# Modulated two-layer network: retention, gated convolutional feed-forward, bidirectional linear recurrence

A Trainium2 kernel in Tile, and a series of changes to it. Each change is traced through the code, then its result is given.

`make_plan` puts the weight matrices into one stream of 128 x 128 blocks, sixteen to a piece, with modulation ("ada") pieces set between them. `load_pieces` brings the pieces, other than the `k` ones, by DMA into four slots of tag `raw`; `prep_units` splits eight blocks at a time into float32r high and low parts, and `mm3` adds three products in PSUM. Modulation pieces other than those of `k` and `g1` queue their products in `adaq`; `tick`, called between matrix products, runs a few of these, the deferred work in `bg`, and timed calls such as `total`, `down` and `up`, which fill `self.mod`. `load_pieces` also runs every queued entry of a piece four or more places back before it loads the next one. Tile orders the engines by the accesses in the order in which the code makes them, and `need` ticks until a modulation group is done.

## The inputs

The reference program's inputs, by name, type and shape:

~~~text
x: float32 [1, 256, 1024]
c: float32 [1, 1024]
ctx: float32 [1, 256, 1024]
c_ctx: float32 [1024]
ada_w: float32 [2, 1024, 6144]
ada_b: float32 [2, 6144]
norm_mix: float32 [2, 1024]
norm_ffn: float32 [2, 1024]
ffn_w_up: float32 [2, 1024, 5632]
ffn_conv_w: float32 [2, 3, 5632]
ffn_conv_b: float32 [2, 5632]
ffn_w_down: float32 [2, 2816, 1024]
ret_w_in: float32 [1, 1024, 6144]
ret_logit_decay: float32 [1, 2, 4]
ret_gn: float32 [1, 2048]
ret_w_out: float32 [1, 2048, 1024]
lru_w_in: float32 [1, 1024, 2560]
lru_conv_w: float32 [1, 4, 1280]
lru_conv_b: float32 [1, 1280]
lru_gate_w: float32 [1, 2, 2, 8, 160, 160]
lru_gate_b: float32 [1, 2, 2, 1280]
lru_lambda: float32 [1, 2, 1280]
lru_w_out: float32 [1, 1280, 1024]
na_w_qkv: float32 [0, 1024, 3072]
na_rpb: float32 [0, 16, 15, 31]
na_w_out: float32 [0, 1024, 1024]
final_norm: float32 [1024]
~~~

## The kernel

This version passes the check below. Parts that the changes do not touch are left out, as marked.

~~~python
from collections import deque
from contextlib import ExitStack
import concourse.bass as bass
import concourse.tile as tile
from concourse import mybir
F32 = mybir.dt.float32
F32R = mybir.dt.float32r
AF = mybir.ActivationFunctionType
ALU = mybir.AluOpType
P = 128
D = 1024
KD = D // P
NT = 512
NS = 256
HEADS = 4
DV = 512
FF = 2816
FCH = FF // P
FA = FCH // 2
W = 1280
WCH = W // P
LBS = 160
EPS = 1e-6
UNIT = 1024
PIECE = 2048
GRID_W = 64
PAR = {}
NPAR = 0
# ... lines 29 to 35 left out
CST = {}
NCST = 0
# ... lines 38 to 41 left out
def gate_ks(c):
    base, r = c // 5 * 5, c % 5
    return [base + k for k in range(max(r - 1, 0), min(r + 1, 4) + 1)]
def qk_cols(h):
    return [2 * h, 2 * h + 1, 8 + 2 * h, 8 + 2 * h + 1]
ADA_GROUPS = {"g1": (0, [4, 5]), "f0": (0, [6, 7, 8, 9, 10, 11]), "l1": (1, [0, 1, 2, 3, 4, 5]),
              "f1": (1, [6, 7, 8, 9, 10, 11])}
LRU_SEQ = [t if len(t) == 1 else (t[0], *map(int, t[1:])) for t in """
x4 y0 y1 x5 g00 g01 x6 g10 g11 s
y2 g20 x7 g21 y3 g30 x8 g31 s
y4 g40 x9 g41 y5 g50 g51 s
y6 g60 y7 g61 g70 g71 s
g80 g81 y8 g90 g91 y9 s""".split()]
def make_plan():
    blocks, marks = [], {}
    def mat(name, ks, cs, kouter=False):
        ks, cs = list(ks), list(cs)
        blocks.extend((name, k, c) for k in ks for c in cs) if kouter else \
            blocks.extend((name, k, c) for c in cs for k in ks)
    def ada(name, at, step=16):
        bs = ADA_GROUPS[name][1]
        for i in range(2 * len(bs)):
            marks.setdefault((at + step * i) // 16 * 16, []).append((name, i // 2, i % 2))
    marks[0] = [("k", 0, 0)]
    marks[16] = [("k", k, 0) for k in (1, 2)]
    marks[32] = [("k", k, 0) for k in (3, 4, 5)]
    marks[48] = [("k", k, 0) for k in (6, 7)]
    ada("g1", 64)
    ada("f0", 128, 24)
    def out(h):
        mat("ret_out", range(4 * h, 4 * h + 4), range(KD))
    for h in range(HEADS):
        if h == 0:
            mat("ret_in", range(KD), qk_cols(0) + [32, 33], True)
            mat("ret_in", range(KD), [34])
        else:
            mat("ret_in", range(KD), qk_cols(h))
            if h < 3:
                out(h - 1)
            mat("ret_in", range(KD), [32 + 4 * h])
        mat("ret_in", range(KD), range(16 + 4 * h, 20 + 4 * h), True)
        mat("ret_in", range(KD), range(32 + 4 * h + (3 if h == 0 else 1), 36 + 4 * h))
    out(2)
    out(3)
    def ffn(layer):
        up, down = f"up{layer}", f"down{layer}"
        if layer == 0:
            ada("l1", len(blocks) + 64, 16)
            ada("f1", len(blocks) + 256, 16)
        for part in range(2):
            ms = list(range(part * FA, part * FA + FA))
            if part == 0:
                mat(up, range(KD), (0, FCH, 1, 1 + FCH), True)
                ms = ms[2:]
            for m in ms:
                mat(up, range(KD), (m, m + FCH))
            if layer == 0 or part == 1:
                mat(down, range(part * FA, part * FA + FA) if layer == 0 else range(FCH), range(KD))
    ffn(0)
    mat("lru_in", range(KD), range(WCH, WCH + 4), True)
# ... lines 102 to 110 left out
    ffn(1)
    assert len(blocks) % 8 == 0
    pieces = []
    for i in range(0, len(blocks), 16):
        pieces.extend(("ada",) + m for m in marks.get(i, []))
        pieces.append(("blk", i))
    assert sum(p[0] == "ada" for p in pieces) == 48
    return blocks, pieces
BLOCKS, PIECES = make_plan()
WBUFS = 5
class Net:
    def __init__(self, ctx, tc, wpk, xt, cv, par, cst, out):
        self.tc, self.nc, self.out = tc, tc.nc, out
        self.d_w, self.d_x, self.d_c, self.d_par, self.d_cst = wpk, xt, cv, par, cst
        self.cp = ctx.enter_context(tc.tile_pool(name="cp", bufs=1))
        self.wp = ctx.enter_context(tc.tile_pool(name="wp", bufs=WBUFS))
        self.gp = ctx.enter_context(tc.tile_pool(name="gp", bufs=1))
        self.pp = ctx.enter_context(tc.tile_pool(name="pp", bufs=8, space=bass.MemoryType.PSUM))
# ... lines 129 to 132 left out
        self.held, self.ahead, self.spread = None, 0, False
        self.piece_of = {p[1] // 16: i for i, p in enumerate(PIECES) if p[0] == "blk"}
        self.bg, self.lagq, self.due, self.now = deque(), deque(), [], 0
        self.ada_ps, self.ada_acc, self.adaq, self.ada_rate = {}, {}, deque(), 4
        self.ada_done = set()
    def slot(self, shape=None, dt=F32, name="t"):
        self.uid += 1
        return self.gp.tile(shape or [P, NT], dt, tag="s", name=f"{name}_{self.uid}", bufs=self.nslot)
    def ps(self, shape=None, name="ps"):
        self.uid += 1
        return self.pp.tile(shape or [P, NT], F32, tag="ps", name=f"{name}_{self.uid}")
    def const(self, shape, dt=F32, name="c"):
        self.uid += 1
        return self.cp.tile(shape, dt, tag=f"{name}_{self.uid}", name=f"{name}_{self.uid}")
    def pc(self, name, i=0, n=1):
        o = PAR[name][0] + i
        return self.par[:, o:o + n]
    def cc(self, name, a=0, n=None):
        w = CST[name][1]
        return self.cst[name][:, a:w if n is None else a + n]
    def defer(self, *fns):
        self.bg.extend(fns)
    def after(self, n, fn):
        self.due.append((self.now + n, fn))
    def lag(self, fn):
        self.lagq.append(fn)
        if len(self.lagq) > 1:
            self.lagq.popleft()()
    def sync(self):
        while self.lagq:
            self.lagq.popleft()()
    def tick(self, n=1):
        self.now += 1
        self.sync()
        ready = [f for t, f in self.due if t <= self.now]
        self.due = [(t, f) for t, f in self.due if t > self.now]
        for f in ready:
            f()
        for _ in range(min(self.ada_rate, len(self.adaq))):
            self.adaq.popleft()[1]()
        for _ in range(min(n, len(self.bg))):
            self.bg.popleft()()
    def flush(self):
        while self.bg:
            self.bg.popleft()()
        self.sync()
    def load_pieces(self, upto):
        while self.npiece <= min(upto, len(PIECES) - 1):
            i = self.npiece
            if PIECES[i][:2] == ("ada", "k"):
                self.raw[i] = [self.slot(name="ak") for _ in range(4)]
                for j, r in enumerate(self.raw[i]):
                    self.nc.sync.dma_start(r, self.d_w[i, :, j * NT:(j + 1) * NT])
                self.npiece += 1
                continue
            while self.adaq and self.adaq[0][0] <= i - 4:
                self.adaq.popleft()[1]()
            n = PIECE if PIECES[i][0] == "ada" else min(PIECE, (len(BLOCKS) - PIECES[i][1]) * P)
            r = self.wp.tile([P, PIECE], F32, tag="raw", name=f"raw{i}", bufs=4)
            self.nc.sync.dma_start(r[:, :n], self.d_w[i, :, :n])
            self.raw[i] = r
            self.npiece += 1
    def prep_units(self, upto):
        first = (self.pos - 1) // 8 if self.held is None else self.held // 8
        last = min(len(BLOCKS) // 8 - 1, max(first, 0) + WBUFS - 1)
        while self.nunit <= min(upto + 1, last):
            u = self.nunit
            pi = self.piece_of[u // 2]
            self.pass_ada(pi)
            self.load_pieces(pi + 1)
            r = self.raw[pi][:, (u % 2) * UNIT:(u % 2 + 1) * UNIT]
            hi = self.wp.tile([P, UNIT], F32R, tag="whi", name=f"whi{u}")
            if self.spread and u % 3 == 1:
                self.nc.gpsimd.tensor_copy(hi, r)
            else:
                self.nc.scalar.copy(hi, r)
            self.units[u] = (r, hi)
            self.nunit += 1
        while self.nlo <= min(upto, last):
            r, hi = self.units[self.nlo]
            lo = self.wp.tile([P, UNIT], F32R, tag="wlo", name=f"wlo{self.nlo}")
# ... lines 214 to 216 left out
    def blk(self, key, n=1):
        b = self.pos
        for q in range(n):
            assert BLOCKS[b + q] == (key[0], key[1], key[2] + q), (BLOCKS[b + q], key)
        self.pos += n
        u = b // 8
        self.prep_units(u + self.ahead)
        hi, lo = self.units[u]
        o = (b % 8) * P
        return hi[:, o:o + n * P], lo[:, o:o + n * P]
    def mm3(self, ps, w, x, start, stop):
        mm = self.nc.tensor.matmul
        mm(ps, w[0], x[0], start=start, stop=False)
        mm(ps, w[0], x[1], start=False, stop=False)
        mm(ps, w[1], x[0], start=False, stop=stop)
    def gemm(self, name, ks, c, rhs, n):
        ps = self.ps()
        ws = {}
        for part in range(len(rhs(ks[0]))):
            for i, k in enumerate(ks):
                if part == 0:
                    ws[k] = self.blk((name, k, c))
                o, x = rhs(k)[part]
                self.mm3(ps[:, o:o + x[0].shape[-1]], ws[k], x, i == 0, i == len(ks) - 1)
        return ps
    def blocks(self, name, ks, cs, kouter=False):
        ks, cs = list(ks), list(cs)
        self.held = self.pos
        return [(k, c) for k in ks for c in cs] if kouter else [(k, c) for c in cs for k in ks]
    def split(self, src, hi, lo):
        self.nc.scalar.copy(hi, src)
        self.lag(lambda: self.nc.vector.tensor_tensor(lo, src, hi.bitcast(F32), ALU.subtract))
    def pass_ada(self, pi):
        while self.npast < pi:
            p = PIECES[self.npast]
            if p[0] == "ada" and p[1] != "k":
                self.ada_piece(self.npast)
            self.npast += 1
    def ada_piece(self, pi):
        _, name, i, half = PIECES[pi]
        layer, bs = ADA_GROUPS[name]
        self.load_pieces(pi + 1)
        r = self.raw[pi]
        nc = self.nc
        first, last = (i, half) == (0, 0), (i, half) == (len(bs) - 1, 1)
        if first:
            self.ada_ps[name] = self.ps(name="ada")
        ps = self.ada_ps[name]
        if name == "g1":
            for j in range(4):
                nc.tensor.matmul(ps[32 * j:32 * j + 32, :], self.strip[:, half * 4 + j, 30 - 2 * i:62 - 2 * i],
                                 r[:, j * 512:(j + 1) * 512], start=first, stop=last, tile_position=(0, 32 * j))
        else:
            if half == 0:
                self.ada_acc[pi] = [self.slot(name="ada") for _ in range(2)]
            acc = self.ada_acc[pi - half] if half == 0 else self.ada_acc[self.ada_prev]
            self.ada_prev = pi
            def product(s, j):
                w, cs = r[:, j * 512:(j + 1) * 512], self.strip[:, half * 4 + j, 30 + s:31 + s]
                if (half, j) == (0, 0):
                    nc.scalar.mul(acc[s], w, cs)
                else:
                    t = self.slot(name="adap")
                    nc.scalar.mul(t, w, cs)
                    nc.gpsimd.tensor_tensor(acc[s], acc[s], t, ALU.add)
            self.adaq.extend((pi, lambda s=s, j=j: product(s, j)) for j in range(4) for s in range(2))
            def total():
                for s in range(2):
                    j = (2 * i + s) % 4
                    nc.tensor.matmul(ps[32 * j:32 * j + 32, :], self.onehot[:, 30 - 2 * i - s:62 - 2 * i - s], acc[s],
                                     start=i < 2, stop=i >= len(bs) - 2, tile_position=(0, 32 * j))
            if half:
                self.adaq.append((pi, lambda: self.after(5, total)))
        if last:
            rows = self.slot(name="adarow")
            def down():
                self.nc.scalar.copy(rows, ps)
            def up():
                self.ada_done.add(name)
                p2 = self.ps([P, 4, 24], name="adat")
                for q in range(4):
                    self.nc.tensor.matmul(p2[:, q, :], rows[:, q * P:(q + 1) * P], self.cc("sel"),
                                          start=True, stop=True)
                for i, b in enumerate(bs):
                    for s in range(2):
                        self.nc.vector.tensor_tensor(self.mod[layer][:, 4 * b:4 * b + 4, s], p2[:, :, 2 * i + s],
                                                     self.pc("ada_b", 48 * layer + 4 * b, 4), ALU.add)
            n = 0 if name == "g1" else 5
            self.adaq.append((pi, lambda: (self.after(n + 1, down), self.after(n + 3, up))))
    def need(self, name):
        while name not in self.ada_done:
            print("NEED", name, len(self.adaq), self.due, self.pos)
            self.tick()
    def ada_k(self, k):
        nc = self.nc
        r = self.raw[PIECES.index(("ada", "k", k, 0))]
        ps = self.ps(name="adak")
        for t in range(KD):
            j = t % 4
            nc.tensor.matmul(ps[32 * j:32 * j + 32, :2 * P], self.strip[:, t, 30:62],
                             r[t // 2][:, t % 2 * 2 * P:(t % 2 + 1) * 2 * P], start=t < 4, stop=t >= 4, tile_position=(0, 32 * j))
        rows = self.slot([P, 2 * P], name="krow")
        nc.scalar.copy(rows, ps[:, :2 * P])
        return rows
    def ada_k2(self, k, rows, a):
        nc = self.nc
        p2 = self.ps([P, 4], name="adat")
        for q in range(2):
            nc.tensor.matmul(p2[:, 2 * q:2 * q + 2], rows[:, q * P:(q + 1) * P], self.cc("sel", 0, 2),
                             start=True, stop=True)
        for q in range(2):
            f = 8 * q + k
            nc.vector.tensor_scalar(self.mod[0][:, f, :], p2[:, 2 * q:2 * q + 2], self.pc("ada_b", f), None, ALU.add)
        self.make_amul(a, 0, "norm_mix", k, k + 1)
    def stats_begin(self):
        self.acc, self.pend = {}, {}
    def stats_add(self, k, s):
        nc = self.nc
        sq = self.slot([P, NS], name="sq")
        nc.scalar.activation(sq, self.xs(k, s), AF.Square)
        if s not in self.acc:
            self.acc[s] = sq
        elif k == KD - 1:
            self.pend[s] = sq
        else:
            nc.gpsimd.tensor_tensor(self.acc[s], self.acc[s], sq, ALU.add)
    def stats_mm(self, s):
        ps = self.ps(name="st")[:, :NS]
        self.nc.tensor.matmul(ps, self.ones_d, self.acc[s], start=True, stop=False)
        self.nc.tensor.matmul(ps, self.ones_d, self.pend[s], start=False, stop=True)
        return self.rstd_of(ps, NS)
    def rstd_of(self, ps, n):
        nc = self.nc
        sd = self.slot([P, n], name="sd")
        nc.scalar.activation(sd, ps, AF.Sqrt, bias=self.eps)
        rs = self.slot([P, n], name="rstd")
        nc.vector.reciprocal(rs, sd)
        return rs
    def make_amul(self, a, layer, which, k0=0, k1=KD):
        p = 1 if which == "norm_mix" else 4
        for s in range(2):
            self.nc.vector.scalar_tensor_tensor(
                a[:, k0:k1, s], self.mod[layer][:, 8 * p + k0:8 * p + k1, s], 1.0,
                self.pc(which, 8 * layer + k0, k1 - k0), ALU.add, ALU.mult)
        return a
    def hchunk(self, layer, which, a, rs, k, s, hi, lo):
        nc = self.nc
        p = 0 if which == "norm_mix" else 3
        t = self.slot([P, NS], name="ht")
        sh = self.mod[layer][:, 8 * p + k, s:s + 1]
        nc.vector.scalar_tensor_tensor(t, self.xs(k, s), a[:, k, s:s + 1], rs, ALU.mult, ALU.mult)
        nc.scalar.activation(hi, t, AF.Identity, bias=sh)
        self.lag(lambda: nc.vector.scalar_tensor_tensor(lo, t, sh, hi.bitcast(F32), ALU.add, ALU.subtract))
    def hwide(self, k, hl):
        if k not in hl:
            hl[k] = (self.slot(dt=F32R, name="hhi"), self.slot(dt=F32R, name="hlo"))
        return hl[k]
    def residual(self, src, layer, p, m, s):
        xx = self.xs(m, s)
        self.nc.vector.scalar_tensor_tensor(xx, src, self.mod[layer][:, 8 * p + m, s:s + 1], xx, ALU.mult, ALU.add)
    def xs(self, k, s):
        return self.x[s][k // 2][:, k % 2, :]
    def softplus_neg(self, v, n, name):
# ... lines 380 to 382 left out
        steps = [
            lambda: nc.scalar.activation(ab, v, AF.Abs),
            lambda: nc.scalar.activation(e, ab, AF.Exp, scale=-1.0),
            lambda: ts(z, e, 2.0, None, ALU.add),
            lambda: nc.vector.reciprocal(w, z),
            lambda: tt(z, e, w, ALU.mult),
# ... lines 389 to 432 left out
    def load_const(self, *names):
        for name in names:
            o, w = CST[name]
            self.cst[name] = self.slot([P, w], name="cst") if w > P else self.const([P, w], name="cst")
            self.nc.sync.dma_start(self.cst[name], self.d_cst[:, o:o + w])
# ... lines 438 to 456 left out
        def squares(s):
            acc = None
            for k in range(4):
                sq = self.slot([P, 2, NS], name="sq0")
                nc.scalar.activation(sq, self.x[s][k], AF.Square)
                if acc is None:
                    acc = sq
                else:
                    nc.vector.tensor_tensor(acc, acc, sq, ALU.add)
            accs.append(acc)
        def scale(s):
            ps = self.ps(name="st")[:, :NS]
            for j in range(2):
                nc.tensor.matmul(ps, self.ones_d, accs[s][:, j, :], start=j == 0, stop=j == 1)
            rs.append(self.rstd_of(ps, NS))
        def warm(n):
            ps = self.ps(name="warm")
            for _ in range(n):
                nc.tensor.matmul(ps, self.ones_d, self.wide, start=True, stop=True)
        def chunk(k):
            rows = self.ada_k(k)
            def rest():
                self.ada_k2(k, rows, a)
                hi, lo = self.hwide(k, hl)
                for s in range(2):
                    self.hchunk(0, "norm_mix", a, rs[s], k, s, hi[:, s * NS:(s + 1) * NS], lo[:, s * NS:(s + 1) * NS])
            return rest
# ... lines 484 to 552 left out
    def ret_scores(self):
# ... lines 554 to 556 left out
        for j in range(3):
# ... lines 558 to 572 left out
            else:
                for i in range(2):
                    sl = slice(i * NS, (i + 1) * NS)
                    nc.vector.scalar_tensor_tensor(t[:, sl], ps[:, sl], 0.0625, dd[i][:, :NS], ALU.mult, ALU.mult)
                    pr.append((hi[:, sl], lo[:, sl]))
            self.split(t, hi, lo)
    def ret_v(self, h, hl):
        nc = self.nc
        pss = [self.ps() for _ in range(4)]
        mm = nc.tensor.matmul
        for k in range(KD):
            wh, wl = self.blk(("ret_in", k, 16 + 4 * h), 4)
# ... lines 585 to 592 left out
        for t in range(4):
            m = self.gp.tile([P, 1], F32, tag="vm", name=f"vm{h}{t}", bufs=4)
            nc.vector.tensor_reduce(m, pss[t], mybir.AxisListType.X, ALU.add)
            nc.vector.tensor_scalar(m, m, -1.0 / DV, None, ALU.mult)
            ms.append(m)
        self.vs = []
        for t in range(4):
# ... lines 600 to 602 left out
            self.lag(lambda t=t, hi=hi, lo=lo: nc.vector.scalar_tensor_tensor(
                lo, pss[t], ms[t], hi.bitcast(F32), ALU.add, ALU.subtract))
            self.vs.append((hi, lo))
    def ret_g(self, h, hl, c):
        ps = self.gemm("ret_in", range(KD), 32 + 4 * h + c, lambda k: [(0, hl[k])], NT)
        self.tick()
        self.silu_g(ps)
    def silu_g(self, ps):
        t = self.slot(name="sg")
        self.nc.scalar.activation(t, ps, AF.Silu)
        self.sg.append(t)
    def ret_av(self):
        nc = self.nc
# ... lines 616 to 618 left out
        for c in range(4):
            ps = self.ps(name="av")
            for j in range(4):
                self.mm3(ps if j < 2 else ps[:, NS:], [t[:, c * P:(c + 1) * P] for t in self.vs[j]], self.pr[j],
                         j == 0, j == 3)
            self.av.append(ps)
            sq = self.slot(name="gsq")
            nc.scalar.activation(sq, ps, AF.Square)
            if acc is None:
                acc = sq
            else:
                nc.vector.tensor_tensor(acc, acc, sq, ALU.add)
        self.gacc = acc
    def ret_stats(self):
        ps = self.ps(name="gst")
        self.nc.tensor.matmul(ps, self.ones_v, self.gacc, start=True, stop=True)
        self.grs = self.rstd_of(ps, NT)
    def ret_z(self, h):
        nc = self.nc
        zs, av, sg, rs = [], self.av, self.avsg, self.grs
        def first(c):
            t = self.slot(name="zt")
            nc.vector.scalar_tensor_tensor(t, av[c], self.pc("gn", 4 * h + c), rs, ALU.mult, ALU.mult)
            nc.vector.tensor_tensor(t, t, sg[c], ALU.mult)
            hi = self.slot(dt=F32R, name="zhi")
            lo = self.slot(dt=F32R, name="zlo")
            return t, hi, lo
        def step(c):
            if c:
                t, hi, lo = prev.pop()
                self.split(t, hi, lo)
                zs.append((hi, lo))
            if c < 4:
                prev.append(first(c))
        prev = []
        self.defer(*[lambda c=c: step(c) for c in range(5)])
        return zs
    def ret_out(self, h, zs):
        self.need("g1")
        for m in range(KD):
            ps = self.gemm("ret_out", range(4 * h, 4 * h + 4), m, lambda k: [(0, zs[k - 4 * h])], NT)
            self.tick()
            for s in range(2):
                self.residual(ps[:, s * NS:(s + 1) * NS], 0, 2, m, s)
    def staged_out(self, name, ks, ms, rhs, layer, p, nxt):
        ks, ms = list(ks), list(ms)
        self.held = self.pos
        ws = {}
        todo = deque()
        for s in range(2):
            sl = slice(s * NS, (s + 1) * NS)
            for i, m in enumerate(ms):
                ps = self.ps()
                for j, k in enumerate(ks):
                    if s == 0:
                        ws[k, m] = self.blk((name, k, m))
                    else:
                        self.held = self.hpos[k, m]
                        self.prep_units(self.pos // 8 + 1)
                    if s == 0:
                        self.hpos[k, m] = self.pos - 1
                    self.mm3(ps[:, :NS], ws[k, m], [t[:, sl] for t in rhs(k)], j == 0, j == len(ks) - 1)
                    if s and todo and (j * 2 + 1) % len(ks) < 2:
                        todo.popleft()()
                self.residual(ps[:, :NS], layer, p, m, s)
                self.stats_add(m, s)
            if s == 0:
                todo.extend(nxt(0))
        self.held = None
        while todo:
            todo.popleft()()
        self.sync()
        return nxt(1)
    def staged_in(self, name, cs, hl, todo):
        cs, todo = list(cs), deque(todo)
        pss = [self.ps() for _ in cs]
        ws = {}
        self.held = self.pos
        for s in range(2):
            for k in range(KD):
                for j, c in enumerate(cs):
                    if s == 0:
                        ws[k, c] = self.blk((name, k, c))
# ... lines 702 to 717 left out
    def norm_steps(self, layer, which, a, s, dst):
        rs = []
        def chunk(k):
            hi, lo = dst(k, s)
            self.hchunk(layer, which, a, rs[0], k, s, hi, lo)
        return [lambda: rs.append(self.stats_mm(s))] + [lambda k=k: chunk(k) for k in range(KD)]
    def retention(self):
        self.hpos = {}
# ... lines 726 to 730 left out
        for h in range(HEADS):
# ... lines 732 to 738 left out
            else:
                qk = []
                for j, c in enumerate(qk_cols(h)):
                    ps = self.gemm("ret_in", range(KD), c, lambda k: [(0, hl[k])], NT)
                    if h == 1 and j == 0:
# ... lines 744 to 775 left out
        self.flush()
        self.need("f0")
        self.stats_begin()
        a = self.make_amul(self.const([P, KD, 2], name="amul"), 0, "norm_ffn")
# ... lines 780 to 788 left out
    def conv3(self, ps, layer, f, ns):
        nc = self.nc
        n = ns * NS
        w = lambda t: self.pc("fcw", (layer * 3 + t) * 44 + f)
        acc = self.slot([P, n], name="cv")
        nc.scalar.activation(acc, ps[:, :n], AF.Identity, scale=w(1), bias=self.pc("fcb", layer * 44 + f))
        p3 = ps[:, :n].rearrange("p (s n) -> p s n", s=ns)
        a3 = acc.rearrange("p (s n) -> p s n", s=ns)
        nc.vector.scalar_tensor_tensor(a3[:, :, 1:], p3[:, :, :NS - 1], w(0), a3[:, :, 1:], ALU.mult, ALU.add)
        nc.vector.scalar_tensor_tensor(a3[:, :, :NS - 1], p3[:, :, 1:], w(2), a3[:, :, :NS - 1], ALU.mult, ALU.add)
        return acc
    def act(self, layer, m, g, psv, ns):
# ... lines 801 to 804 left out
        nc.vector.tensor_tensor(g, g, v, ALU.mult)
        def last():
            if ns == 2:
                hi, lo = self.slot(dt=F32R, name="fzhi"), self.slot(dt=F32R, name="fzlo")
            else:
                t = self.slot([P, 2, NS], dt=F32R, name="fz")
                hi, lo = t[:, 0, :], t[:, 1, :]
            self.split(g, hi, lo)
            self.zs[m] = (hi, lo)
        self.defer(last)
    def ffn_up(self, layer, m, rhs, ns):
        up = f"up{layer}"
        psg = self.gemm(up, range(KD), m, rhs, ns * NS)
        self.tick()
        g = self.conv3(psg, layer, m, ns)
        psv = self.gemm(up, range(KD), m + FCH, rhs, ns * NS)
        self.tick()
        self.act(layer, m, g, psv, ns)
    def ffn0(self, todo):
        self.zs = {}
        hl = self.hl
        pss = self.staged_in("up0", (0, FCH, 1, 1 + FCH), lambda k, s: [t[:, s * NS:(s + 1) * NS] for t in hl[k]],
                             todo)
        for m in range(2):
            g = self.conv3(pss[2 * m], 0, m, 2)
            self.act(0, m, g, pss[2 * m + 1], 2)
        rhs = lambda k: [(0, hl[k])]
        zr = lambda k: [(0, self.zs[k])]
        for part in range(2):
            ks = range(part * FA, part * FA + FA)
            for m in ks:
                if m >= 2:
                    self.ffn_up(0, m, rhs, 2)
            self.flush()
            if part == 0:
                for c in range(KD):
                    ps = self.gemm("down0", ks, c, zr, NT)
                    self.tick()
                    for s in range(2):
                        self.residual(ps[:, s * NS:(s + 1) * NS], 0, 5, c, s)
            else:
                self.need("l1")
                self.stats_begin()
                a = self.make_amul(self.const([P, KD, 2], name="amul"), 1, "norm_mix")
                for c in range(6):
                    ps = self.gemm("down0", ks, c, zr, NT)
                    self.tick()
                    for s in range(2):
                        self.residual(ps[:, s * NS:(s + 1) * NS], 0, 5, c, s)
                        self.stats_add(c, s)
                self.hx = {}
                def dst(k, s):
                    t = self.slot([P, 2, NS], dt=F32R, name="hx")
                    self.hx[k, s] = (t[:, 0, :], t[:, 1, :])
                    return self.hx[k, s]
                return self.staged_out("down0", ks, range(6, KD), lambda k: self.zs[k], 0, 5,
                                       lambda s: self.norm_steps(1, "norm_mix", a, s, dst))
    def ffn1(self):
        self.zs = {}
        self.need("f1")
        a = self.make_amul(self.const([P, KD, 2], name="amul"), 1, "norm_ffn")
        hl = {}
        def dst(k, s):
            t = self.slot([P, 2, NS], dt=F32R, name="hx")
            hl[k] = (t[:, 0, :], t[:, 1, :])
            return hl[k]
        todo = deque(self.norm_steps(1, "norm_ffn", a, 1, dst))
        todo.popleft()()
        todo.popleft()()
        cs = (0, FCH, 1, 1 + FCH)
        pss = [self.ps() for _ in cs]
        for k in range(KD):
            if todo:
                todo.popleft()()
            if k == KD - 1:
                self.sync()
            for j, c in enumerate(cs):
                self.mm3(pss[j][:, :NS], self.blk(("up1", k, c)), hl[k], k == 0, k == KD - 1)
        for m in range(2):
            g = self.conv3(pss[2 * m], 1, m, 1)
            self.act(1, m, g, pss[2 * m + 1], 1)
        rhs = lambda k: [(0, hl[k])]
        for m in range(2, FCH):
            self.ffn_up(1, m, rhs, 1)
        self.flush()
        self.stats_begin()
        for c in range(KD):
            ps = self.gemm("down1", range(FCH), c, lambda k: [(0, self.zs[k])], NS)
            self.residual(ps[:, :NS], 1, 5, c, 1)
            self.stats_add(c, 1)
    def xbr(self, c, ps):
# ... lines 896 to 901 left out
        for t, sh in ((1, 1), (0, 2)):
            nc.vector.scalar_tensor_tensor(a3[:, :, sh:], p3[:, :, :NS - sh], w(t), a3[:, :, sh:],
                                           ALU.mult, ALU.add)
        nc.vector.scalar_tensor_tensor(a3[:, :, :NS - 1], p3[:, :, 1:], w(3), a3[:, :, :NS - 1],
                                       ALU.mult, ALU.add)
        hi = self.slot(dt=F32R, name="xhi")
        lo = self.slot(dt=F32R, name="xlo")
        self.xcs[c] = (acc, (hi, lo))
        self.defer(lambda: self.split(acc, hi, lo))
    def gates(self, c, d):
# ... lines 912 to 924 left out
        nc.scalar.activation(a, a, AF.Exp, scale=self.sp4[:, j:j + 1], bias=self.sp4[:, j:j + 1])
        nc.vector.scalar_tensor_tensor(p, p, 1.0, xc, ALU.add, ALU.mult)
        return a, p, t
    def scan(self, d, a, u, s):
        nc = self.nc
        nc.vector.scalar_tensor_tensor(s, a, 1.0, s, ALU.add, ALU.mult)
        nc.vector.tensor_tensor(u, u, s, ALU.mult)
        if d == 0:
            nc.vector.tensor_tensor_scan(u, a, u, 0.0, ALU.mult, ALU.add)
        else:
            r = lambda t, a0: t[:, a0:a0 + NS][:, ::-1]
            nc.vector.tensor_tensor_scan(r(u, 0), r(a, 0), r(u, 0), 0.0, ALU.mult, ALU.add)
            nc.vector.tensor_tensor_scan(r(u, NS), r(a, NS), r(u, NS), u[:, 0:1], ALU.mult, ALU.add)
    def lru(self, todo):
        nc = self.nc
# ... lines 940 to 947 left out
        def one(c, d, a, u, s):
# ... lines 949 to 951 left out
            else:
                z = self.slot([P, NS], name="lz")
                nc.vector.tensor_tensor(z, hs[c][:, NS:], u[:, NS:], ALU.add)
                nc.vector.tensor_tensor(z, z, gy[c], ALU.mult)
                zz = self.slot([P, 2, NS], dt=F32R, name="lzz")
                def last():
                    self.split(z, zz[:, 0, :], zz[:, 1, :])
                    zs[c] = (zz[:, 0, :], zz[:, 1, :])
                self.bg.insert(min(1, len(self.bg)), last)
        for kind, *idx in LRU_SEQ:
            if kind == "x":
# ... lines 963 to 966 left out
            elif kind == "y":
# ... lines 968 to 972 left out
                gy[c] = y
                ys.append(y)
            elif kind == "g":
                parts.append((*idx,) + self.gates(*idx))
            else:
                for q in parts:
                    nc.scalar.activation(q[4], q[4], AF.Sqrt, scale=0.25)
                for y in ys:
                    nc.scalar.activation(y, y, AF.Gelu_apprx_tanh)
                self.defer(*[lambda q=q: one(*q) for q in parts])
                parts, ys = [], []
        self.spread = False
        self.stats_begin()
        pss = [self.ps() for _ in range(KD - 1)]
        for k in range(WCH - 2):
            while k not in zs:
                self.tick()
            for m in range(KD - 1):
                self.mm3(pss[m][:, :NS], self.blk(("lru_out", k, m)), zs[k], k == 0, False)
            self.tick()
        self.flush()
        for m in range(KD):
            if m < KD - 1:
                for k in (WCH - 2, WCH - 1):
                    self.mm3(pss[m][:, :NS], self.blk(("lru_out", k, m)), zs[k], False, k == WCH - 1)
                ps = pss[m]
            else:
                ps = self.gemm("lru_out", range(WCH), m, lambda k: [(0, zs[k])], NS)
            self.residual(ps[:, :NS], 1, 2, m, 1)
            self.stats_add(m, 1)
    def finish(self):
        nc = self.nc
        rs = self.stats_mm(1)
        for k in range(KD):
            o = self.slot([P, NS], name="o")
            nc.vector.scalar_tensor_tensor(o, self.xs(k, 1), self.pc("final_norm", k), rs, ALU.mult, ALU.mult)
            nc.sync.dma_start(self.out[k], o)
    def run(self):
        with self.tc.manual_schedule():
            self.lru(self.ffn0(self.retention()))
            self.ffn1()
            self.finish()
def shape_constants():
    import numpy as np
    half = D // HEADS // 2
    freqs = np.float32(10000.0) ** (-np.arange(0, half, 2, dtype=np.float32) / np.float32(half))
    t = np.arange(NS)
    cst = np.zeros((P, NCST), np.float32)
    def put(name, a):
        o, w = CST[name]
        cst[:, o:o + w] = a
    cos, sin = [], []
    for pos in (t // GRID_W, t % GRID_W):
        ang = freqs[:, None] * pos.astype(np.float32)[None, :]
        cos.append(np.concatenate([np.cos(ang), np.cos(ang)], 0))
        sin.append(np.concatenate([np.sin(ang), -np.sin(ang)], 0))
    put("cos", np.concatenate(cos, 1))
    put("sin", np.concatenate(sin, 1))
# ... lines 1031 to 1040 left out
def pack(inputs):
# ... lines 1042 to 1046 left out
    for l in range(2):
        mats[f"up{l}"] = a["ffn_w_up"][l]
        mats[f"down{l}"] = a["ffn_w_down"][l]
    for d in range(2):
        for g in range(2):
# ... lines 1052 to 1054 left out
            mats[f"gate{d}{g}"] = m
    wpk = np.zeros((len(PIECES), P, PIECE), f)
    for i, p in enumerate(PIECES):
        if p[0] == "ada":
            _, name, b, half = p
            if name == "k":
                w = np.concatenate([a["ada_w"][0][:, b * P:(b + 1) * P], a["ada_w"][0][:, D + b * P:D + (b + 1) * P]], 1)
                wpk[i] = w.reshape(KD, P, 2 * P).transpose(1, 0, 2).reshape(P, PIECE)
                continue
            l, bs = ADA_GROUPS[name]
            w = a["ada_w"][l][half * 512:(half + 1) * 512, bs[b] * 512:(bs[b] + 1) * 512]
            wpk[i] = w.reshape(4, P, 512).transpose(1, 0, 2).reshape(P, PIECE)
        else:
            for q, (name, k, c) in enumerate(BLOCKS[p[1]:p[1] + 16]):
                wpk[i, :, q * P:(q + 1) * P] = mats[name][k * P:(k + 1) * P, c * P:(c + 1) * P]
    x = np.concatenate([a["ctx"][0], a["x"][0]], 0)
# ... lines 1071 to 1073 left out
    def put(name, v):
        o, w = PAR[name]
        par[:, o:o + w] = np.reshape(v, (w, P)).T
# ... lines 1077 to 1090 left out
def build(nc, arrays):
    args = [nc.dram_tensor(n, v.shape, mybir.dt.from_np(v.dtype), kind="ExternalInput").ap()
            for n, v in arrays.items()]
    out = nc.dram_tensor("out", (KD, P, NS), F32, kind="ExternalOutput").ap()
    with tile.TileContext(nc) as tc:
        with ExitStack() as ctx:
            Net(ctx, tc, *args, out).run()
def kernel(**inputs):
    import numpy as np
    import concourse.bacc as bacc
    from concourse.bass_utils import run_bass_kernel_spmd
    arrays = pack(inputs)
    nc = bacc.Bacc("TRN2", target_bir_lowering=False, num_devices=1)
    build(nc, arrays)
    r = run_bass_kernel_spmd(nc, [arrays], core_ids=[0])
    o = r.results[0]["out"]
    return np.ascontiguousarray(o.reshape(D, NS).T).reshape(1, NS, D)
~~~

## The check

Each version is built for the chip and then run in the instruction-level simulator with its race detector on. The run must end, and the outputs must be finite and agree with the reference within bounds. A version can fail by a data race (a PSUM bank conflict among them), a semaphore race, a deadlock, NaN or inf, wrong values, a read of memory that it has not written, or a refusal by the build. The simulator fills memory that was never written with NaN and refuses most reads of bytes that still belong to an earlier tile. Tile gives a tile its slot at its first write; tiles of one tag take their slots in the order in which the code first writes them, while other ready work may be reordered; a deadlock over slots is found when the kernel is built.

## Change 1, to the kernel above

~~~diff
--- before.py
+++ after.py
@@ -67,7 +67,7 @@
     marks[32] = [("k", k, 0) for k in (3, 4, 5)]
     marks[48] = [("k", k, 0) for k in (6, 7)]
     ada("g1", 64)
-    ada("f0", 128, 24)
+    ada("f0", 144, 24)
     def out(h):
         mat("ret_out", range(4 * h, 4 * h + 4), range(KD))
     for h in range(HEADS):
@@ -286,7 +286,7 @@
                     nc.tensor.matmul(ps[32 * j:32 * j + 32, :], self.onehot[:, 30 - 2 * i - s:62 - 2 * i - s], acc[s],
                                      start=i < 2, stop=i >= len(bs) - 2, tile_position=(0, 32 * j))
             if half:
-                self.adaq.append((pi, lambda: self.after(5, total)))
+                self.adaq.append((pi, lambda: self.after(2, total)))
         if last:
             rows = self.slot(name="adarow")
             def down():
@@ -301,7 +301,7 @@
                     for s in range(2):
                         self.nc.vector.tensor_tensor(self.mod[layer][:, 4 * b:4 * b + 4, s], p2[:, :, 2 * i + s],
                                                      self.pc("ada_b", 48 * layer + 4 * b, 4), ALU.add)
-            n = 0 if name == "g1" else 5
+            n = 0 if name == "g1" else 2
             self.adaq.append((pi, lambda: (self.after(n + 1, down), self.after(n + 3, up))))
     def need(self, name):
         while name not in self.ada_done:
@@ -843,7 +843,6 @@
                     for s in range(2):
                         self.residual(ps[:, s * NS:(s + 1) * NS], 0, 5, c, s)
             else:
-                self.need("l1")
                 self.stats_begin()
                 a = self.make_amul(self.const([P, KD, 2], name="amul"), 1, "norm_mix")
                 for c in range(6):
@@ -861,7 +860,6 @@
                                        lambda s: self.norm_steps(1, "norm_mix", a, s, dst))
     def ffn1(self):
         self.zs = {}
-        self.need("f1")
         a = self.make_amul(self.const([P, KD, 2], name="amul"), 1, "norm_ffn")
         hl = {}
         def dst(k, s):
@@ -1000,6 +998,9 @@
                 ps = self.gemm("lru_out", range(WCH), m, lambda k: [(0, zs[k])], NS)
             self.residual(ps[:, :NS], 1, 2, m, 1)
             self.stats_add(m, 1)
+        for i, p in enumerate(PIECES):
+            if p[:2] == ("ada", "f1"):
+                self.ada_piece(i)
     def finish(self):
         nc = self.nc
         rs = self.stats_mm(1)
~~~

The change starts the `f0` pieces later, shortens the delays before `total`, `down` and `up`, removes `need("l1")` and `need("f1")`, and calls `ada_piece` for every `f1` piece at the end of `lru`. Two things are to be checked: whether `up` has written the columns of `self.mod[1]` before each `make_amul` reads them, and whether `self.raw[i]` still owns its slot when those calls' products read it.

The last piece of `l1` or `f1` queues `after(5, up)`, since `n` is now 2, and `load_pieces` runs every entry four or more pieces back before each load. The last `l1` piece stands before block 752, so its entries have run when block 768 is taken; part 1's eleven `ffn_up` calls then tick 22 times before `make_amul`. The last `f1` piece, before block 944, is drained by block 976, and `lru`'s `range(WCH - 2)` loop ticks eight times. Both reads follow `up`.

A tile keeps its slot until its last access. The new calls queue second reads of every `f1` tile after `lru`'s work, so the `f1` pieces before blocks 768, 784, 800 and 816 keep all four `raw` slots, and the piece of blocks 816 to 831 gets none.

One of these four slots frees only through `product`, which first writes a tile of tag `s`. That write comes after `conv3`'s `cv` tile for `m` 14, which needs blocks 824 to 831, in the piece without a slot. The circle is closed: a deadlock.

Verdict: it deadlocks.

Result: the version deadlocked.

~~~text
DeadlockException: Deadlock detected!
Tile raw91_5806 (needed by I-5807, InstDMACopy from kernel.py::192) is waiting for a slot of tag 'raw' of pool 'wp' (bufs=4); all of that tag's slots are held by raw84_5424, raw86_5519, raw88_5602, raw90_5697.
If the tiles on a line above must be live at the same time, raise bufs= for their tag or give some of them another tag.
  line 1105, in kernel: build(nc, arrays)
  line 1096, in build: with tile.TileContext(nc) as tc:
~~~

## Change 2, to the kernel above

~~~diff
--- before.py
+++ after.py
@@ -66,8 +66,8 @@
     marks[16] = [("k", k, 0) for k in (1, 2)]
     marks[32] = [("k", k, 0) for k in (3, 4, 5)]
     marks[48] = [("k", k, 0) for k in (6, 7)]
-    ada("g1", 64)
-    ada("f0", 128, 24)
+    ada("g1", 64, 24)
+    ada("f0", 160, 24)
     def out(h):
         mat("ret_out", range(4 * h, 4 * h + 4), range(KD))
     for h in range(HEADS):
@@ -262,31 +262,26 @@
         if first:
             self.ada_ps[name] = self.ps(name="ada")
         ps = self.ada_ps[name]
-        if name == "g1":
-            for j in range(4):
-                nc.tensor.matmul(ps[32 * j:32 * j + 32, :], self.strip[:, half * 4 + j, 30 - 2 * i:62 - 2 * i],
-                                 r[:, j * 512:(j + 1) * 512], start=first, stop=last, tile_position=(0, 32 * j))
-        else:
-            if half == 0:
-                self.ada_acc[pi] = [self.slot(name="ada") for _ in range(2)]
-            acc = self.ada_acc[pi - half] if half == 0 else self.ada_acc[self.ada_prev]
-            self.ada_prev = pi
-            def product(s, j):
-                w, cs = r[:, j * 512:(j + 1) * 512], self.strip[:, half * 4 + j, 30 + s:31 + s]
-                if (half, j) == (0, 0):
-                    nc.scalar.mul(acc[s], w, cs)
-                else:
-                    t = self.slot(name="adap")
-                    nc.scalar.mul(t, w, cs)
-                    nc.gpsimd.tensor_tensor(acc[s], acc[s], t, ALU.add)
-            self.adaq.extend((pi, lambda s=s, j=j: product(s, j)) for j in range(4) for s in range(2))
-            def total():
-                for s in range(2):
-                    j = (2 * i + s) % 4
-                    nc.tensor.matmul(ps[32 * j:32 * j + 32, :], self.onehot[:, 30 - 2 * i - s:62 - 2 * i - s], acc[s],
-                                     start=i < 2, stop=i >= len(bs) - 2, tile_position=(0, 32 * j))
-            if half:
-                self.adaq.append((pi, lambda: self.after(5, total)))
+        if half == 0:
+            self.ada_acc[pi] = [self.slot(name="ada") for _ in range(2)]
+        acc = self.ada_acc[pi - half] if half == 0 else self.ada_acc[self.ada_prev]
+        self.ada_prev = pi
+        def product(s, j):
+            w, cs = r[:, j * 512:(j + 1) * 512], self.strip[:, half * 4 + j, 30 + s:31 + s]
+            if (half, j) == (0, 0):
+                nc.scalar.mul(acc[s], w, cs)
+            else:
+                t = self.slot(name="adap")
+                nc.scalar.mul(t, w, cs)
+                nc.gpsimd.tensor_tensor(acc[s], acc[s], t, ALU.add)
+        self.adaq.extend((pi, lambda s=s, j=j: product(s, j)) for j in range(4) for s in range(2))
+        def total():
+            for s in range(2):
+                j = (2 * i + s) % 4
+                nc.tensor.matmul(ps[32 * j:32 * j + 32, :], self.onehot[:, 30 - 2 * i - s:62 - 2 * i - s], acc[s],
+                                 start=i < 2, stop=i >= len(bs) - 2, tile_position=(0, 32 * j))
+        if half:
+            self.adaq.append((pi, lambda: self.after(2, total)))
         if last:
             rows = self.slot(name="adarow")
             def down():
@@ -301,8 +296,7 @@
                     for s in range(2):
                         self.nc.vector.tensor_tensor(self.mod[layer][:, 4 * b:4 * b + 4, s], p2[:, :, 2 * i + s],
                                                      self.pc("ada_b", 48 * layer + 4 * b, 4), ALU.add)
-            n = 0 if name == "g1" else 5
-            self.adaq.append((pi, lambda: (self.after(n + 1, down), self.after(n + 3, up))))
+            self.adaq.append((pi, lambda: (self.after(3, down), self.after(5, up))))
     def need(self, name):
         while name not in self.ada_done:
             print("NEED", name, len(self.adaq), self.due, self.pos)
~~~

The change sends `g1` through the `product` and `total` path used by the other groups, respaces the `g1` pieces, starts the `f0` pieces later, and shortens the other groups' delays before `total`, `down` and `up`. Two things are to be checked: whether `total` has written all four partition groups of the `g1` tile in `ada_ps` before `down` copies it, and whether `need("g1")` ends with every `g1` piece already queued.

`g1` has two entries, so `i` is 0 or 1, and `j = (2 * i + s) % 4` gives groups 0 and 1, then 2 and 3. Each gets one matmul over 32 partitions and 512 columns, with `start=i < 2` and `stop=i >= len(bs) - 2` both true. The Trainium skill (PSUM) says that a starting matmul clears bits only in the quadrants it writes, so the four are independent. `adaq` is popped in order: products, `after(2, total)`, then `after(3, down)`. All four groups are issued before the copy, and Tile orders the copy behind them.

`tick` passes no pieces, so `need` ends only if all four are queued. They stand before blocks 64, 80, 112 and 128; `ret_out` for head 0 starts at block 128. Head 1's last q/k column is a `gemm` on blocks 120 to 127, unit 15. With `held` at `None`, unit 16 is prepared by then, and its `pass_ada` has queued the fourth piece. The ticks in `need` then pop four entries each, and `up` adds `g1` to `ada_done` five ticks after the last.

Verdict: it passes the check.

Result: the version passed the check.

## Change 3, on top of change 2

~~~diff
--- before.py
+++ after.py
@@ -648,7 +648,6 @@
         self.defer(*[lambda c=c: step(c) for c in range(5)])
         return zs
     def ret_out(self, h, zs):
-        self.need("g1")
         for m in range(KD):
             ps = self.gemm("ret_out", range(4 * h, 4 * h + 4), m, lambda k: [(0, zs[k - 4 * h])], NT)
             self.tick()
~~~

The change removes the `need("g1")` call at the head of `ret_out`, and with it any ticks that call would run. Two things are to be checked: whether the deferred `step` calls have filled `zs` before the first `gemm` of `ret_out` indexes it, and whether `up` for `g1` has written its columns of `self.mod[0]` before the first `residual` reads them.

`step` calls leave `self.bg` through `tick` and append to `zs`; `gemm` looks up `zs[0]` to `zs[3]` in Python while it emits matmuls. A short list would stop the tracing there, and the lookup touches no column of `self.mod`.

`residual(..., 0, 2, m, s)` reads column `16 + m` of `self.mod[0]`, which only `up` for `g1` writes. The fourth `g1` piece stands before block 128, where `ret_out` for head 0 begins. `prep_units` passes it with unit 16, three units ahead, while head 1's second q/k `gemm` takes block 104. It queues eight products, the `total` entry and the closing entry. At four per tick the third tick reaches the closing entry, and `after(5, up)` makes `up` run in the eighth. `load_pieces` does not shorten this: the piece has index 19 and is drained only when piece 23 is loaded.

In the plan only the rest of that `gemm` and the next two lie between, so few ticks run: any in the handling of their columns, which is partly left out, and the single `self.tick()` before the first `residual`. That instruction is issued ahead of `up`, so Tile has no write to order it behind, and it reads bytes of `self.mod[0]` that were never written.

Verdict: it reads memory that it has not written, or goes out of bounds.

Result: the version read memory that it had not written, or went out of bounds.

~~~text
RuntimeError: Attempt to read data for sbuf tensor mod_44_162 (id: 52) accessed memory that's uninitialized
~~~

## Change 4, on top of change 2

~~~diff
--- before.py
+++ after.py
@@ -837,7 +837,6 @@
                     for s in range(2):
                         self.residual(ps[:, s * NS:(s + 1) * NS], 0, 5, c, s)
             else:
-                self.need("l1")
                 self.stats_begin()
                 a = self.make_amul(self.const([P, KD, 2], name="amul"), 1, "norm_mix")
                 for c in range(6):
@@ -855,7 +854,6 @@
                                        lambda s: self.norm_steps(1, "norm_mix", a, s, dst))
     def ffn1(self):
         self.zs = {}
-        self.need("f1")
         a = self.make_amul(self.const([P, KD, 2], name="amul"), 1, "norm_ffn")
         hl = {}
         def dst(k, s):
~~~

The change removes `need("l1")` from the second part of `ffn0` and `need("f1")` from the start of `ffn1`. Two things are to be checked: whether `up` for `l1` is issued before `make_amul` with `"norm_mix"` reads `self.mod[1]` in `ffn0`, and whether `up` for `f1` is issued before `make_amul` with `"norm_ffn"` reads `self.mod[1]` in `ffn1`.

`l1` has twelve pieces, before blocks 576 to 752; the last has index 82. `load_pieces` runs every entry with `self.adaq[0][0] <= i - 4`, so loading piece 86 empties the queue of `l1`. Preparing block 768 calls `load_pieces(pi + 1)` with `pi` 85, and that block lies in part 0's `down0`. From there `total`, `down` and `up` are due in two, three and five ticks. Part 1's `ffn_up` calls for `m` 11 to 21 tick 22 times before `make_amul` reads columns 8 to 15. `up` has been issued, and Tile orders the read behind its writes.

The last `f1` piece stands before block 944, with index 106. Block 976, piece 109, is prepared no later than block 968, at `c` 1 of part 1's `down0`; that loads piece 110, so the closing entry of `f1` has run by then. `up` is due at most five ticks later. The `gemm` calls for `c` 1 to 5 bring five ticks, and the `range(WCH - 2)` loop in `lru` brings eight more. `ffn1` starts after `lru`, so columns 32 to 39 are written before its `make_amul` reads them.

Verdict: it passes the check.

Result: the version passed the check.

## Change 5, on top of change 4

~~~diff
--- before.py
+++ after.py
@@ -992,6 +992,9 @@
                 ps = self.gemm("lru_out", range(WCH), m, lambda k: [(0, zs[k])], NS)
             self.residual(ps[:, :NS], 1, 2, m, 1)
             self.stats_add(m, 1)
+        for i, p in enumerate(PIECES):
+            if p[:2] == ("ada", "f1"):
+                self.ada_piece(i)
     def finish(self):
         nc = self.nc
         rs = self.stats_mm(1)
~~~

The change adds a loop at the end of `lru` that calls `ada_piece` for every `f1` entry of `PIECES`. Two things are to be checked: whether each `self.raw[i]` still owns its slot of tag `raw` when the products queued by these calls read it, and whether `self.mod[1]` holds correct `f1` values at every read by `make_amul`, `hchunk` and `residual` in `ffn1`.

The `f1` pieces were loaded once, before blocks 768, 784 and so on to 944, each followed by the block piece it precedes. At the end of `lru`, `load_pieces(pi + 1)` finds them already loaded, and `ada_piece` queues products on the old `self.raw[pi]`. A tile's slot is released after its last access, so these late reads extend each `f1` tile past `lru`. The four pieces before blocks 768, 784, 800 and 816 thus hold every slot of `bufs=4`, and the DMA for blocks 816 to 831 has no slot.

A release needs `product`, whose `nc.scalar.mul` first writes `acc[s]` or `t`, a tile of tag `s`. Tiles of that tag are first written in code order, so it waits behind the `cv` tile of `conv3` for `m` 14 in `ffn0`. That tile needs column 14 of `up0`, blocks 824 to 831, which belong to the DMA without a slot. Each waits for the other: a deadlock at build.

For `self.mod[1]`, the original `up` already precedes `ffn1`, and the second pass sums the same pieces; its values are never reached.

Verdict: it deadlocks.

Result: the version deadlocked.

~~~text
DeadlockException: Deadlock detected!
Tile raw91_5886 (needed by I-5887, InstDMACopy from kernel.py::192) is waiting for a slot of tag 'raw' of pool 'wp' (bufs=4); all of that tag's slots are held by raw84_5504, raw86_5599, raw88_5682, raw90_5777.
If the tiles on a line above must be live at the same time, raise bufs= for their tag or give some of them another tag.
  line 1099, in kernel: build(nc, arrays)
  line 1090, in build: with tile.TileContext(nc) as tc:
~~~
